# A change to a kernel

A Trainium2 kernel in Tile. Each change is traced through the code before it is run; then its result is given, and at the end why.

## The inputs

From the reference program:

~~~python
D_MODEL = 2048
BATCH = 1
SEQ = 256
DEPTH = 1
CHUNK = 64
MEM_LEN = 256
D_MIX = D_MODEL
D_POOL = D_MIX // 2
POOL_WINDOWS = (2, 4, 8, 16)
N_POOL_GROUPS = len(POOL_WINDOWS)
POOL_GROUP = D_POOL // N_POOL_GROUPS
D_GLA = D_MIX - D_POOL
GLA_HEADS = 4
GLA_DV = D_GLA // GLA_HEADS
GLA_DK = GLA_DV // 2
D_GLA_K = GLA_HEADS * GLA_DK
GLA_GATE_RANK = 16
GLA_GATE_TEMP = 16.0
XATTN_HEADS = 4
XATTN_HEAD_DIM = D_MODEL // XATTN_HEADS
D_FF = ((8 * D_MODEL // 3 + 255) // 256) * 256
RMS_EPS = 1e-6
IN_SPLITS = (D_POOL,
             D_POOL + D_GLA_K,
             D_POOL + 2 * D_GLA_K,
             D_POOL + 2 * D_GLA_K + D_GLA,
             D_POOL + 2 * D_GLA_K + 2 * D_GLA)
IN_COLS = D_POOL + 2 * D_GLA_K + 2 * D_GLA + GLA_GATE_RANK
kernel_name = "hymba_pool_gla_macaron_memxattn"
_drawn_inputs = setup_inputs
def setup_inputs(seed: int = 0) -> dict:
    key = jax.random.key(seed)
    ks = jax.random.split(key, 32)
    def dense(k, shape, fan_in):
        return jax.random.normal(k, shape, jnp.float32) * (fan_in ** -0.5)
    def gain(k, shape):
        return 1.0 + 0.02 * jax.random.normal(k, shape, jnp.float32)
    L = DEPTH
    return {
        "x": jax.random.normal(ks[0], (BATCH, SEQ, D_MODEL), jnp.float32),
        "mem": jax.random.normal(ks[1], (BATCH, MEM_LEN, D_MODEL), jnp.float32),
        "ffn1_norm": gain(ks[2], (L, D_MODEL)),
        "ffn1_w_gate": dense(ks[3], (L, D_MODEL, D_FF), D_MODEL),
        "ffn1_w_up": dense(ks[4], (L, D_MODEL, D_FF), D_MODEL),
        "ffn1_w_down": dense(ks[5], (L, D_FF, D_MODEL), D_FF),
        "mix_norm": gain(ks[6], (L, D_MODEL)),
        "w_in": dense(ks[7], (L, D_MODEL, IN_COLS), D_MODEL),
        "pool_w": dense(ks[8], (L, N_POOL_GROUPS, POOL_GROUP, POOL_GROUP), POOL_GROUP),
        "pool_scale": 1.0 + 0.1 * jax.random.normal(ks[9], (L, D_POOL), jnp.float32),
        "gla_w_a2": dense(ks[10], (L, GLA_GATE_RANK, D_GLA_K), GLA_GATE_RANK),
        "gla_b_a": 0.1 * jax.random.normal(ks[11], (L, D_GLA_K), jnp.float32),
        "gla_head_norm": gain(ks[12], (L, D_GLA)),
        "w_out": dense(ks[13], (L, D_MIX, D_MODEL), D_MIX),
        "xattn_norm": gain(ks[14], (L, D_MODEL)),
        "mem_norm": gain(ks[15], (L, D_MODEL)),
        "xattn_w_q": dense(ks[16], (L, D_MODEL, D_MODEL), D_MODEL),
        "xattn_w_kv": dense(ks[17], (L, D_MODEL, 2 * D_MODEL), D_MODEL),
        "xattn_w_o": dense(ks[18], (L, D_MODEL, D_MODEL), D_MODEL),
        "ffn2_norm": gain(ks[19], (L, D_MODEL)),
        "ffn2_w_gate": dense(ks[20], (L, D_MODEL, D_FF), D_MODEL),
        "ffn2_w_up": dense(ks[21], (L, D_MODEL, D_FF), D_MODEL),
        "ffn2_w_down": dense(ks[22], (L, D_FF, D_MODEL), D_FF),
        "final_norm": gain(ks[23], (D_MODEL,)),
    }
def setup_inputs(seed=0):
    import zlib
    import numpy as np
    out = dict(_drawn_inputs(seed))
    spreads = {}
    factors = {'ffn1_norm': 5.649,
     'mix_norm': 3.272,
     'gla_b_a': 3.692,
     'gla_head_norm': 8.0,
     'xattn_norm': 8.0,
     'mem_norm': 8.0,
     'ffn2_norm': 21.445,
     'final_norm': 8.263}
    for name, (base, spread) in spreads.items():
        noise = np.random.default_rng([zlib.crc32(name.encode()), seed]).standard_normal(out[name].shape)
        drawn = base * np.exp(spread * noise) if base else spread * noise
        out[name] = __import__('jax').numpy.asarray(drawn.astype(out[name].dtype))
    for name, factor in factors.items():
        out[name] = (out[name] * factor).astype(out[name].dtype)
    return out
~~~

## The kernel

This version passes the check below. Parts that the changes do not touch are left out, as marked.

~~~python
from contextlib import ExitStack
import concourse.bass as bass
import concourse.tile as tile
from concourse import mybir
from concourse.masks import make_identity
F32 = mybir.dt.float32
F32R = mybir.dt.float32r
AF = mybir.ActivationFunctionType
ALU = mybir.AluOpType
AX = mybir.AxisListType
PSUM = bass.MemoryType.PSUM
P = 128
D = 2048
S = 256
M = 256
FF = 5632
KT = D // P
NB = 512
CH = 64
H = 4
DK = 128
DV = 256
EPS = 1e-6
XHD = D // H
WINDOWS = (2, 4, 8, 16)
PAD = 16
G_FFN1, G_MIX, G_X, G_MEM, G_FFN2, G_PS, G_HN, G_BA, G_END = 0, 16, 32, 48, 64, 80, 88, 96, 100
class Stream:
    AHEAD = 2
    RAW = 3
    FIRST = 4
    def __init__(self):
        self.items = []
        self.units = []
        self.pending = []
    def _flush(self):
        due = [f for n, f in self.pending if n <= 0]
        self.pending = [(n, f) for n, f in self.pending if n > 0]
        self.items += [(None, f) for f in due]
    def op(self, f, after=0):
        self.pending.append((after, f))
        self._flush()
    def unit(self, load, f, split=None, prepare=None):
        self.items.append((len(self.units), f))
        self.units.append((load, split, prepare))
        self.pending = [(n - 1, h) for n, h in self.pending]
        self._flush()
    def emit(self, load, prepare, split):
        done, w, late = -1, {}, []
        for u, f in self.items:
            if u is None:
                f()
                continue
            ahead = 1 if u < self.FIRST else self.AHEAD
            while done < min(u + ahead, len(self.units) - 1):
                done += 1
                while late:
                    late.pop(0)()
                if done + 1 < len(self.units):
                    prepare(done + 1, self.units[done + 1][2])
                w[done], rest = split(done, self.units[done][1])
                def finish(done=done, rest=rest):
                    if rest:
                        rest()
                    if done + self.RAW < len(self.units):
                        load(done + self.RAW)
                if rest:
                    late.append(finish)
                else:
                    finish()
            f(*w.pop(u))
def build(ctx, tc, I, out):
    nc = tc.nc
    st = Stream()
    head = ctx.enter_context(tc.tile_pool(name="head", bufs=1))
    main = ctx.enter_context(tc.tile_pool(name="main", bufs=1))
    wpool = ctx.enter_context(tc.tile_pool(name="wpool", bufs=1))
    const = ctx.enter_context(tc.tile_pool(name="const", bufs=1))
    tmp = ctx.enter_context(tc.tile_pool(name="tmp", bufs=1))
    psum = ctx.enter_context(tc.tile_pool(name="psum", bufs=4, space=PSUM))
    scope = {"stack": None}
    def open_scope(name):
        def f():
            scope["stack"] = ExitStack()
            scope["pool"] = scope["stack"].enter_context(
                tc.tile_pool(name=name, bufs=1, reuse_waits="tile")
            )
        return f
    def close_scope():
        scope["stack"].close()
        scope["stack"] = None
    def ptile(name):
        return psum.tile([P, 2, NB], F32, tag="ps", name=name)
    def four(ps):
        return ps.rearrange("p a (b c) -> p (a b) c", c=S)
    cnt = [0]
    def uid(s):
        cnt[0] += 1
        return f"{s}{cnt[0]}"
    def ctile():
        return scope["pool"].tile([P, 2, S], F32, tag="c", name=uid("c"), bufs=2)
    def ttile():
        return scope["pool"].tile([P, 2, S], F32, tag="t", name=uid("t"), bufs=3)
    LINE = 32
    def whole_lines(pool, shape, dt, tag, name, bufs=1):
        n = 1
        for s in shape[1:]:
            n *= s
        t = pool.tile([shape[0], -(-n // LINE) * LINE], dt, tag=tag, name=name, bufs=bufs)[:, :n]
        if len(shape) == 3:
            t = t.rearrange("p (a b) -> p a b", b=shape[2])
        elif len(shape) == 4:
            t = t.rearrange("p (a b c) -> p a b c", b=shape[2], c=shape[3])
        return t
    def ctl(name, shape):
        return whole_lines(const, shape, F32, name, name)
    ident = head.tile([P, P], F32, tag="ident", name="ident")
    make_identity(nc, ident)
    ones = const.tile([P, P], F32, tag="ones", name="ones")
    nc.vector.memset(ones, 1.0)
    invc = ctl("invc", [P, PAD])
    for t in range(PAD):
        nc.gpsimd.memset(invc[:, t : t + 1], 1.0 / (t + 1))
    gains = ctl("gains", [P, G_END])
    Rcol = ctl("Rcol", [P, 2])
    Rm = ctl("Rm", [P, 2])
    ss = ctl("ss", [P, 2, 8])
    sums = ctl("sums", [P, 2])
    chain = ctl("chain", [P, 2, 8])
    dram = ctx.enter_context(tc.tile_pool(name="dram", bufs=1, space=bass.MemoryType.DRAM))
    X = [dram.tile([S, 2 * NB], F32, tag=f"X{b}", name=f"X{b}") for b in range(2)]
    xs = main.tile([P, KT, 2, S], F32R, tag="xs", name="xs")
    ys = main.tile([P, KT, 2, S], F32R, tag="ys", name="ys")
    def gcol(i):
        return gains[:, i : i + 1]
    def bc(r, n=2):
        return r.unsqueeze(1).to_broadcast([P, n, r.shape[1]])
    def f32(ap):
        return ap.bitcast(F32)
    def rsqrt(dst, sums, n, w):
        v, r = chain[:, 0, :w], chain[:, 1, :w]
        nc.vector.tensor_scalar(
            out=v, in0=sums, scalar1=0.25 / n, scalar2=0.25 * EPS, op0=ALU.mult, op1=ALU.add
        )
        nc.scalar.activation(r, v, AF.Sqrt)
        nc.vector.reciprocal(out=dst, in_=r)
        if w == 1:
            nc.vector.tensor_scalar(
                out=v, in0=v, scalar1=dst, scalar2=r, op0=ALU.mult, op1=ALU.add
            )
        else:
            nc.vector.tensor_tensor(out=v, in0=v, in1=dst, op=ALU.mult)
            nc.vector.tensor_tensor(out=v, in0=v, in1=r, op=ALU.add)
        nc.vector.reciprocal(out=dst, in_=v)
    def diagonal(col):
        d = scope["pool"].tile([P, P], F32, tag="diag", name=uid("diag"), bufs=4)
        nc.vector.tensor_scalar_mul(d, ident, col)
        return d
    def spread(ps, t, d):
        nc.tensor.matmul(ps[:, t * P : (t + 1) * P], ones, d, start=True, stop=True)
    def split_scaled(dst, kt, src, scale):
        hi = nc.scalar.activation(dst[:, kt, 0, :], src, AF.Copy, scale=scale)
        nc.vector.scalar_tensor_tensor(
            out=dst[:, kt, 1, :], in0=src, scalar=scale, in1=f32(dst[:, kt, 0, :]),
            op0=ALU.mult, op1=ALU.subtract,
        )
        return hi
    def split(hi, lo, src):
        nc.scalar.copy(hi, src)
        nc.vector.tensor_tensor(out=lo, in0=src, in1=f32(hi), op=ALU.subtract)
    def split_pair(dst, kt, src):
        split(dst[:, kt : kt + 2, 0, :], dst[:, kt : kt + 2, 1, :], src)
    def row_squares(src, c):
        for h in range(2):
            j = tmp.tile([P, S], F32, tag="j", name=uid("j"), bufs=2)
            nc.scalar.activation(j, src[h], AF.Square, accum_out=ss[:, h, c : c + 1])
    diag, rows = {}, {}
    def finish_norm(n, spread_too=True):
        nc.vector.tensor_reduce(out=sums, in_=ss[:, :, :n], axis=AX.X, op=ALU.add)
        rsqrt(Rcol, sums, D, 2)
        if spread_too:
            diag["R"] = [diagonal(Rcol[:, t : t + 1]) for t in range(2)]
    def spread_norm():
        ps = ptile(uid("ps"))
        for t in range(2):
            spread(ps[:, 0, :], t, diag["R"][t])
        R = rows["R"] = scope["pool"].tile([P, S], F32, tag="R", name=uid("R"))
        nc.vector.tensor_copy(R, ps[:, 0, :S])
    def joined(ps, dst, scale=None):
        c = ctile()
        nc.scalar.copy(c, ps[:, :, S:])
        nc.vector.tensor_tensor(out=dst, in0=ps[:, :, :S], in1=c, op=ALU.add)
        if scale is not None:
            nc.vector.tensor_tensor(out=dst, in0=dst, in1=bc(scale), op=ALU.mult)
    def block_a(srcs, act, evict, delays=(0, 1)):
        n_k = 4 * len(srcs)
        held = {}
        def unit(gi):
            def fn(wh, wl):
                if gi == 0:
                    held["ps"] = [ptile(uid("pa")) for _ in range(2)]
                wh, wl = (w.rearrange("p (k n) -> p k n", n=NB) for w in (wh, wl))
                for kk in range(4):
                    k = 4 * gi + kk
                    last = k == n_k - 1
                    a = act[:, k]
                    for n in range(4):
                        ps = held["ps"][n // 2][:, n % 2, :]
                        cols = slice(n * P, (n + 1) * P)
                        parts = [(ps, wh[:, kk, cols], a.rearrange("p a b -> p (a b)")),
                                 (ps[:, S:], wl[:, kk, cols], a[:, 0, :])]
                        if last:
                            parts.reverse()
                        for i, (o, w, x) in enumerate(parts):
                            nc.tensor.matmul(
                                o, w, x, start=k == 0 and i == 0, stop=last and i == 1
                            )
            return fn
        for gi, src in enumerate(srcs):
            st.unit(src, unit(gi))
        for p in range(2):
            st.op(lambda p=p: evict(p, held["ps"][p]), delays[p])
    def products(ps, act, k, h, wh, wl, first, last):
        tok = slice(h * P, (h + 1) * P)
        parts = [(act[:, k, 0, tok], wh), (act[:, k, 0, tok], wl), (act[:, k, 1, tok], wh)]
        for i, (a, w) in enumerate(parts):
            nc.tensor.matmul(ps, a, w, start=first and i == 0, stop=last and i == 2)
    def block_t(srcs, act, evict, delays=(0, 0)):
        n_k = 2 * len(srcs)
        held = {}
        def unit(gi):
            def fn(wh, wl):
                if gi == 0:
                    held["ps"] = [ptile(uid("pt")) for _ in range(2)]
                wh, wl = (w.rearrange("p (k j n) -> p k j n", j=2, n=NB) for w in (wh, wl))
                for j in range(2):
                    for kk in range(2):
                        k = 2 * gi + kk
                        for h in range(2):
                            products(held["ps"][j][:, h, :], act, k, h, wh[:, kk, j], wl[:, kk, j],
                                     k == 0, k == n_k - 1)
            return fn
# ... lines 243 to 246 left out
    def part_sums(act, ext, i, g):
        t = scope["pool"].tile([P, 4 * NB], F32, tag="T", name=uid("T"))
# ... lines 249 to 262 left out
    def add_weights(u, raw):
        t = scope["pool"].tile([P, 4 * NB], F32, tag="T", name=f"T{u}")
        w = raw.rearrange("p (b n) -> p b n", n=NB)
        v = t.rearrange("p (b n) -> p b n", n=NB)
        nc.vector.tensor_tensor(
            out=v[:, 0:2], in0=w[:, 1:3], in1=w[:, 0:1].to_broadcast([P, 2, NB]), op=ALU.add
        )
        nc.vector.tensor_tensor(out=v[:, 2], in0=v[:, 0], in1=w[:, 2], op=ALU.add)
        nc.vector.tensor_tensor(out=v[:, 3], in0=v[:, 2], in1=w[:, 3], op=ALU.add)
        return t
    def split_seven(u, raw, t):
        th, tl = (
            wpool.tile([P, 4 * NB], F32R, tag=n, name=f"{n}{u}", bufs=st.AHEAD + 1)
# ... lines 276 to 279 left out
        if True:
            r = [
                scope["pool"].tile([P, 3 * NB], F32R, tag=n, name=f"{n}{u}", bufs=2)
# ... lines 283 to 287 left out
    def seven(banks, act, ext, i, g, first, later, weights):
# ... lines 289 to 300 left out
        for n in order:
            (a, b), wh, wl = table[n]
            for j, (x, w) in enumerate(((a, wh), (a, wl), (b, wh))):
                nc.tensor.matmul(
                    banks[n], x, w, start=first and j == 0,
                    stop=not later and n in ("P1", "P5", "P6", "P7") and j == 2,
                )
    def block_s(srcs, act, ext, pairs, evict, delays=(0, 0)):
        held, n = {}, len(srcs)
        def open_banks():
            a, b, c, d = (ptile(uid("pt")) for _ in range(4))
            held["ps"] = (d, c)
            held["parts"] = (a, b)
            held["banks"] = {
                "P1": a[:, 0], "P6": a[:, 1], "P7": b[:, 0], "P5": b[:, 1],
                "P2": c[:, 0], "P4": c[:, 1], "P3": d[:, 0],
            }
        def unit_s(g):
            def fn(weights):
                if g == pairs[0]:
                    open_banks()
                seven(held["banks"], act, ext, pairs.index(g), g, g == pairs[0], g != pairs[-1],
                      weights)
            return fn
        def unit_p(g):
            def fn(wh, wl):
                wh, wl = (w.rearrange("p (k j n) -> p k j n", j=2, n=NB) for w in (wh, wl))
                for j in (1, 0):
                    for h in range(2):
                        for kk in range(2):
                            fresh = (j, h) == (0, 1) and g == min(set(range(n)) - set(pairs)) and kk == 0
                            products(held["ps"][j][:, h, :], act, 2 * g + kk, h, wh[:, kk, j],
                                     wl[:, kk, j], fresh, g == n - 1 and kk == 1)
            return fn
        def combine():
            e = held["e"] = scope["pool"].tile([P, 4, NB], F32, tag="sg", name=uid("sg"), bufs=2)
            a, b = held["parts"]
            nc.scalar.copy(e[:, 0], a[:, 0])
            nc.vector.tensor_tensor(out=e[:, 3], in0=a[:, 1], in1=e[:, 0], op=ALU.add)
            nc.vector.tensor_tensor(
                out=e[:, 1:3], in0=b, in1=e[:, 3:4].to_broadcast([P, 2, NB]), op=ALU.add
            )
            nc.vector.tensor_tensor(out=e[:, 3], in0=b[:, 1], in1=e[:, 1], op=ALU.add)
        def join(j):
            e = held["e"][:, 0:2] if j else held["e"][:, 2:4]
            nc.vector.tensor_tensor(
                out=e, in0=held["ps"][j], in1=e, op=ALU.add if j else ALU.subtract
            )
            evict(j, e)
# ... lines 350 to 360 left out
        held = {}
        def unit(gi):
            def fn(wh, wl):
                if gi == 0:
                    held["ps"] = ptile(uid("pb"))
                wh, wl = (w.rearrange("p (k n) -> p k n", n=NB) for w in (wh, wl))
                for kk in range(4):
                    k = 4 * gi + kk
                    for h in range(2):
                        products(held["ps"][:, h, :], act, k, h, wh[:, kk], wl[:, kk],
                                 k == 0, k == n_k - 1)
            return fn
# ... lines 373 to 375 left out
    def wload(dst, w, k0, n, n0, cols=NB):
        nc.sync.dma_start(
            dst, w[k0 * P : (k0 + n) * P, n0 : n0 + cols].rearrange("(k p) n -> p k n", p=P)
        )
    def wblock(w, n0, k0=0, nk=KT):
        def src(k):
            return lambda raw: wload(raw.rearrange("p (k n) -> p k n", n=NB), w, k, 4, n0)
        return [src(k0 + k) for k in range(0, nk, 4)]
# ... lines 384 to 386 left out
            def load(raw):
                raw = raw.rearrange("p (k n) -> p k n", n=2 * NB)
                if len(loaded) < 3:
                    for kk in range(2):
                        parts = (0, NB) if not loaded else (0,)
                        for c in parts:
                            n = 2 * NB // len(parts)
                            wload(raw[:, kk : kk + 1, c : c + n], w, k + kk, 1, n0 + c, n)
                            next(first_loads, None)
                else:
                    wload(raw, w, k, 2, n0, 2 * NB)
                loaded.append(1)
            return load
        return [src(k0 + k) for k in range(0, nk, 2)]
    def wtwo(wa, wb, n0, k0=0, nk=KT):
        def src(k):
            def load(raw):
                raw = raw.rearrange("p (k j n) -> p k j n", j=2, n=NB)
                for j, w in enumerate((wa, wb)):
                    wload(raw[:, :, j, :], w, k, 2, n0)
            return load
        return [src(k0 + k) for k in range(0, nk, 2)]
    def gain_columns(names, queue):
        t = rows["gain"] = scope["pool"].tile([P, P], F32, tag="gain", name=uid("gain"), bufs=2)
        nc.vector.memset(t, 0.0)
        for name, at, n in names:
            queue.dma_start(t[at : at + n, :], I[name].rearrange("o (k p) -> (o k) p", p=P))
    def turn_gains(lo, hi):
        ps = ptile(uid("pgain"))
        nc.tensor.transpose(ps[:, 0, :P], rows["gain"], ident)
        nc.vector.tensor_copy(gains[:, lo:hi], ps[:, 0, lo:hi])
    xrows = {}
    def x_tile(b):
        xrows[b] = scope["pool"].tile([P, 2, 2 * NB], F32, tag="sg", name=uid("x"), bufs=2)
        return xrows[b]
    def load_x(c):
        b = c // 4
        if c % 4 == 0:
            x_tile(b)
        at = (c % 4) * S
        nc.sync.dma_start(
            xrows[b][:, :, at : at + S],
            I["x"][0].rearrange("(h p) d -> p h d", p=P)[:, :, c * S : (c + 1) * S],
        )
    def first_load_order():
        for c in range(1, 8):
            load_x(c)
            yield
    first_loads = first_load_order()
    def x_cols(c, n):
        b = c // (2 * NB)
        return xrows[b][:, :, c - b * 2 * NB : c - b * 2 * NB + n]
    def x_chunk(c):
        v = ptile(uid("px"))[:, 0, :].rearrange("p (a b) -> p a b", a=2)
        k = 2 * c
        for j in range(2):
            for h in range(2):
                nc.tensor.transpose(
                    v[:, j, h * P : (h + 1) * P], x_cols((k + j) * P, P)[:, h], ident
                )
        for j in range(2):
            rows["hi", c] = split_scaled(xs, k + j, v[:, j, :], gcol(G_FFN1 + k + j))
    def x_squares(c):
        with tc.issue_after(rows["hi", c].ins):
            row_squares([x_cols(c * S, S)[:, h] for h in range(2)], c)
    def more_gains():
        gain_columns(
            [("mix_norm", G_MIX, 16), ("xattn_norm", G_X, 16), ("mem_norm", G_MEM, 16),
             ("ffn2_norm", G_FFN2, 16), ("pool_scale", G_PS, 8), ("gla_head_norm", G_HN, 8),
             ("gla_b_a", G_BA, 4)], nc.sync,
        )
    def fetch_x(b, src=None):
        t = x_tile(b)
        for h in range(2):
            rows_h = slice(h * P, (h + 1) * P)
            nc.sync.dma_start(
                t[:, h], X[b][rows_h, :] if src is None else src[rows_h, b * 2 * NB : (b + 1) * 2 * NB]
            )
    def store_x(b):
        for h in range(2):
            nc.sync.dma_start(X[b][h * P : (h + 1) * P, :], xrows[b][:, h])
    def residual(scale, b):
        def evict(j, ps):
            x = x_cols((2 * b + j) * NB, NB)
            nc.vector.scalar_tensor_tensor(
                out=x, in0=ps, scalar=scale, in1=x, op0=ALU.mult, op1=ALU.add
            )
            if j:
                store_x(b)
        return evict
    def fold(c, gain):
        v = four(ptile(uid("px")))
        x = x_cols(c * NB, NB)
        for j in range(4):
            for h in range(2):
                nc.tensor.transpose(
                    v[:, j, h * P : (h + 1) * P], x[:, h, j * P : (j + 1) * P], ident
                )
        for j in range(4):
            split_scaled(xs, 4 * c + j, v[:, j, :], gcol(gain + 4 * c + j))
        for h in range(2):
            q = tmp.tile([P, NB], F32, tag="j", name=uid("j"), bufs=2)
            nc.scalar.activation(q, x[:, h], AF.Square, accum_out=ss[:, h, c : c + 1])
    def into_x(w, act, scale, gain=None, k0=0, nk=KT, spread_too=True, src=None):
        for b in range(2):
            st.op(lambda b=b: fetch_x(b, src), 2)
            block_t(wwide(w, b * 2 * NB, k0, nk), act, residual(scale, b))
            if gain is not None:
                for j in range(2):
                    st.op(lambda c=2 * b + j: fold(c, gain), 1)
        if gain is not None:
            st.op(lambda: finish_norm(4, spread_too), 2)
            if spread_too:
                st.op(spread_norm, 3)
    FF_PARTS = ((0, 4), (4, 4), (8, 3))
    PAIRS = (0, 2, 4)
    def pair_sums(g, delay):
        def f():
            if g == PAIRS[0]:
                rows["xe"] = scope["pool"].tile(
                    [P, len(PAIRS), 2, 4, P], F32R, tag="xe", name=uid("xe")
                )
            part_sums(xs, rows["xe"], PAIRS.index(g), g)
        st.op(f, delay)
    class Ext:
        def __getitem__(self, i):
            return rows["xe"][i]
    def ffn(wg, wu, wd, down):
        gate = {}
        def hidden():
            e = scope["pool"].tile([P, 4, NB], F32, tag="sg", name=uid("sg"), bufs=2)
            return {0: e[:, 2:4], 1: e[:, 0:2]}
        def ev_gate(j, c, fresh):
            if fresh and fresh == 1 + j:
                gate["new"] = hidden()
            g = gate["new"][j] if fresh else c
            gate[j] = g
            for h in range(2):
                nc.scalar.activation(g[:, h, :], c[:, h, :], AF.Silu, scale=Rcol[:, h : h + 1])
        def ev_up(j, c):
            g = gate[j]
            for h in range(2):
                nc.vector.scalar_tensor_tensor(
                    out=g[:, h, :], in0=c[:, h, :], scalar=Rcol[:, h : h + 1], in1=g[:, h, :],
                    op0=ALU.mult, op1=ALU.mult,
                )
        def turn(g, k):
            v = four(ptile(uid("ph")))
            for i in range(4):
                for h in range(2):
                    nc.tensor.transpose(
                        v[:, i, h * P : (h + 1) * P], g[:, h, i * P : (i + 1) * P], ident
                    )
            split(ys[:, k : k + 4, 0, :], ys[:, k : k + 4, 1, :], v)
        for lo, n in FF_PARTS:
            for b in range(0, n - 1, 2):
                n0 = (lo + b) * NB
                if lo == b == 0:
                    block_t(wwide(wg, n0), xs, lambda j, ps: ev_gate(j, ps, 1))
                else:
                    block_s(wwide(wg, n0), xs, Ext(), PAIRS, lambda j, c: ev_gate(j, c, 0))
                block_s(wwide(wu, n0), xs, Ext(), PAIRS, ev_up)
                held = {}
                st.op(lambda held=held: held.update(gate))
                wait = PAIRS[-1] + 2 if b + 2 < n - 1 else 1
                for j in range(2):
                    st.op(lambda j=j, b=b, held=held: turn(held[j], 4 * (b + j)), wait)
            if n % 2:
                def both(j, ps):
                    if j:
                        ev_up(0, ps)
                    else:
                        ev_gate(0, ps, 1)
                block_t(wtwo(wg, wu, (lo + n - 1) * NB), xs, both)
                st.op(lambda n=n: turn(gate[0], 4 * (n - 1)), 1)
            down(wd, 4 * lo, 4 * n, lo + n == FF // NB)
    st.op(lambda: turn_gains(0, G_MIX))
    for c in range(8):
        st.op(lambda c=c: x_chunk(c), c - 1)
    for c in range(8):
        st.op(lambda c=c: x_squares(c), 6)
    st.op(lambda: finish_norm(8, False), 7)
    st.op(more_gains, 8)
    st.op(lambda: turn_gains(G_MIX, G_END), 20)
    def down_first(wd, k0, nk, last):
        into_x(wd, ys, 0.5, G_MIX if last else None, k0, nk, src=None if k0 else I["x"][0])
    for g in PAIRS:
        pair_sums(g, 5)
    ffn(I["ffn1_w_gate"][0], I["ffn1_w_up"][0], I["ffn1_w_down"][0], down_first)
    st.op(close_scope, 1)
    st.op(open_scope("s_mix"), 1)
    w_in = I["w_in"][0]
    mix = {}
    def mt(name, shape, tag=None, bufs=1):
        t = whole_lines(scope["pool"], shape, F32, tag or name, uid(name), bufs)
        mix[name] = t
        return t
    def mixer_constants():
        keep = mt("keep", [P, S])
        nc.gpsimd.memset(keep, 1.0)
        for c in range(S // CH):
            nc.gpsimd.memset(keep[:, c * CH : c * CH + 1], 0.0)
        wa2 = mt("wa2", [32, H * DK])
        for i in range(2):
            nc.sync.dma_start(wa2[16 * i : 16 * i + 16, :], I["gla_w_a2"][0])
    st.op(mixer_constants, 2)
    def m4():
        return scope["pool"].tile([P, 2 * 2 * (S + PAD)], F32, tag="m4", name=uid("m4"), bufs=3)
    def as_pad(t):
        return t[:, : 2 * (S + PAD)].rearrange("p (a b) -> p a b", a=2)
    def as_four(t):
        return t[:, : 4 * S].rearrange("p (a b) -> p a b", a=4)
    def ev_pool(b):
        def evict(p, ps):
            g = 2 * b + p
            w = WINDOWS[g]
            u, s0, s1 = (as_pad(m4()) for _ in range(3))
            L = S + PAD
            nc.gpsimd.memset(u[:, :, :PAD], 0.0)
            joined(ps, u[:, :, PAD:], rows["R"])
            src, dst, other, n = u, s0, s1, 1
            while n < w:
                lo = 2 * n - 1
                nc.vector.tensor_tensor(
                    out=dst[:, :, lo:L], in0=src[:, :, lo:L], in1=src[:, :, lo - n : L - n], op=ALU.add
                )
                src, dst, other, n = dst, other, dst, 2 * n
            nc.vector.scalar_tensor_tensor(
                out=src[:, :, PAD : PAD + w - 1], in0=src[:, :, PAD : PAD + w - 1], scalar=float(w),
                in1=bc(invc[:, : w - 1]), op0=ALU.mult, op1=ALU.mult,
            )
            nc.vector.scalar_tensor_tensor(
                out=src[:, :, PAD:], in0=src[:, :, PAD:], scalar=1.0 / w, in1=u[:, :, PAD:],
                op0=ALU.mult, op1=ALU.subtract,
            )
            split_pair(ys, 8 + 2 * g, src[:, :, PAD:])
        return evict
    def load_pool(raw):
        nc.sync.dma_start(
            raw.rearrange("p (g t d) -> p g t d", g=4, t=2),
            I["pool_w"][0].rearrange("g (t p) d -> p g t d", p=P),
        )
    def pool_unit(wh, wl):
        wh, wl = (w.rearrange("p (g t d) -> p g t d", g=4, t=2) for w in (wh, wl))
        for g in range(4):
            ps = ptile(uid("pp"))
            for dt in range(2):
                parts = [(w, ct, a) for ct in range(2) for w, a in ((wh, 0), (wl, 0), (wh, 1))]
                for n, (w, ct, a) in enumerate(parts):
                    nc.tensor.matmul(
                        ps[:, dt, :S], w[:, g, ct, dt * P : (dt + 1) * P],
                        ys[:, 8 + 2 * g + ct, a, :], start=n == 0, stop=n == 5,
                    )
            mix["pp", g] = ps
    def pool_out(g):
        for dt in range(2):
            split_scaled(ys, 2 * g + dt, mix["pp", g][:, dt, :S], gcol(G_PS + 2 * g + dt))
    def load_a(raw):
        nc.sync.dma_start(
            raw[:, : KT * 16].rearrange("p (k c) -> p k c", c=16),
            w_in[:, 8 * NB :].rearrange("(k p) c -> p k c", p=P),
        )
    def split_a(w, raw):
        src = raw[:, : KT * 16].rearrange("p (k c) -> p k c", c=16)
        v = w.rearrange("p (k c) -> p k c", c=P)
        nc.vector.tensor_scalar_mul(v, bc(ident, KT), 0.0)
        split(v[:, :, 0:16], v[:, :, 16:32], src)
    def a_unit(w):
        ps = mix["pa"] = ptile(uid("pa"))
        w = w.rearrange("p (k c) -> p k c", c=P)
        for k in range(KT):
            nc.tensor.matmul(
                ps[:, 0, :], w[:, k, :], xs[:, k].rearrange("p a b -> p (a b)"),
                start=k == 0, stop=k == KT - 1,
            )
    def ev_a():
        ps = mix["pa"]
        c = ctile()
        t = mt("aT", [32, S])
        nc.scalar.copy(c[:32, 0, :], ps[:32, 0, S:])
        nc.vector.tensor_tensor(out=t, in0=ps[:32, 0, :S], in1=c[:32, 0, :], op=ALU.add)
        nc.vector.tensor_tensor(out=t, in0=t, in1=rows["R"][:32, :], op=ALU.mult)
    def decay():
        v = four(ptile(uid("pz")))
        for h in range(H):
            nc.tensor.matmul(
                v[:, h, :], mix["wa2"][:, h * DK : (h + 1) * DK], mix["aT"], start=True, stop=True
            )
        z, e, cum = (as_four(m4()) for _ in range(3))
        for h in range(H):
            nc.scalar.activation(z[:, h, :], v[:, h, :], AF.Identity, bias=gcol(G_BA + h))
        nc.scalar.activation(e, z, AF.Abs)
        nc.scalar.activation(e, e, AF.Exp, scale=-1.0)
        nc.scalar.activation(e, e, AF.Ln, bias=1.0)
        nc.vector.scalar_tensor_tensor(
            out=z, in0=z, scalar=0.0, in1=e, op0=ALU.min, op1=ALU.subtract
        )
        for h in range(H):
            nc.vector.tensor_tensor_scan(
                out=cum[:, h, :], data0=mix["keep"], data1=z[:, h, :], initial=0.0,
# ... lines 687 to 689 left out
        E = mt("E", [P, 4 * 4])
# ... lines 691 to 700 left out
        F = mt("F", [P, 3, 4])
# ... lines 702 to 704 left out
    def ev_q(p, ps):
        if p == 0:
            mt("q", [P, H, S])
        q = mix["q"][:, 2 * p : 2 * p + 2, :]
        joined(ps, q)
        nc.vector.scalar_tensor_tensor(
            out=q, in0=q, scalar=DK ** -0.5, in1=bc(rows["R"]), op0=ALU.mult, op1=ALU.mult
        )
    def ev_k(p, ps):
        if p == 0:
            mt("k", [P, H, S])
        k = mix["k"][:, 2 * p : 2 * p + 2, :]
        joined(ps, k)
        nc.vector.tensor_tensor(out=k, in0=k, in1=mix["e"][:, 2 * p : 2 * p + 2, :], op=ALU.mult)
# ... lines 719 to 727 left out
        st.op(lambda g=g: pool_out(g))
    def ev_v(b):
        def evict(ps):
            if b == 0:
                mt("v", [P, 2, 2 * NB])
                s = mt("ST", [P, 2, S])
                nc.gpsimd.memset(s[64:128, 0, 0:CH], 0.0)
                nc.gpsimd.memset(s[64:128, 1, 2 * CH : 3 * CH], 0.0)
            for h in range(2):
                nc.scalar.activation(
                    mix["v"][:, h, b * NB : (b + 1) * NB], ps[:, h, :], AF.Copy, scale=Rcol[:, h : h + 1]
                )
        return evict
    def scores(h):
# ... lines 742 to 744 left out
        QD = m4()
        at = (0, 3 * CH, 5 * CH)
# ... lines 747 to 754 left out
        ps = ptile(uid("pq"))
        for j in range(4):
            part = slice((j % 2) * CH, (j % 2 + 1) * CH)
            rhs = QD[:, at[j] + j * CH : at[j] + S] if j < 3 else q[:, 3 * CH :]
            nc.tensor.matmul(
                ps[part, j // 2, j * CH : S], kd[:, j * CH : (j + 1) * CH], rhs, start=True, stop=True
            )
        s = mix["ST"]
# ... lines 763 to 765 left out
    def attend(h):
        s, v = mix["ST"], mix["v"]
        po = ptile(uid("po"))
        for vt in range(2):
            col = h * DV + vt * P
            nc.tensor.matmul(
                po[:, vt, :S], v[:, 0, col : col + P], s[:, 0, :], start=True, stop=False
            )
            nc.tensor.matmul(
                po[:, vt, 2 * CH : S], v[:, 1, col : col + P], s[:, 1, 2 * CH :], start=False, stop=True
            )
        if h % 2 == 0:
# ... lines 778 to 782 left out
    def head_squares(h):
        sq = mix["osq", h]
        nc.vector.tensor_tensor(out=sq[:, 0, :], in0=sq[:, 0, :], in1=sq[:, 1, :], op=ALU.add)
    def head_norms(b):
        pn = ptile(uid("pn"))
        for i in range(2):
            sq = mix["osq", 2 * b + i]
            for t in range(2):
                nc.tensor.matmul(
                    pn[:, 0, 2 * i + t : 2 * i + t + 1], sq[:, 0, t * P : (t + 1) * P],
                    ones[:, 0:1], start=True, stop=True,
                )
        r = mt("r", [P, 4])
        rsqrt(r, pn[:, 0, :4], DV, 4)
        mix["diag"] = [diagonal(r[:, i : i + 1]) for i in range(4)]
    def head_scale(b):
        ps = ptile(uid("ps"))
        for i in range(4):
            spread(ps[:, i // 2, :], i % 2, mix["diag"][i])
        for i in range(2):
            oz = mix["oz", b][:, 2 * i : 2 * i + 2, :]
            nc.vector.tensor_tensor(out=oz, in0=oz, in1=bc(ps[:, i, :S]), op=ALU.mult)
    def ev_g(b):
        def evict(p, ps):
            h = 2 * b + p
            t = ttile()
            joined(ps, t, rows["R"])
            nc.scalar.activation(t, t, AF.Silu)
            for vt in range(2):
                nc.vector.scalar_tensor_tensor(
                    out=t[:, vt, :], in0=mix["oz", b][:, 2 * p + vt, :], scalar=gcol(G_HN + 2 * h + vt),
                    in1=t[:, vt, :], op0=ALU.mult, op1=ALU.mult,
                )
            split_pair(ys, 8 + 2 * h, t)
# ... lines 817 to 824 left out
        st.op(lambda b=b: head_norms(b), 4)
        st.op(lambda b=b: head_scale(b), 5)
# ... lines 827 to 829 left out
    st.op(open_scope("s_x"), 1)
    xa = {}
    def xt(name, shape, dt=F32, tag=None, bufs=1):
        t = whole_lines(scope["pool"], shape, dt, tag or name, uid(name), bufs)
        xa[name] = t
        return t
    def mem_in():
        for h in range(2):
            t = xt(f"mem{h}", [P, D], tag="kv", bufs=2)
            nc.sync.dma_start(t, I["mem"][0, h * P : (h + 1) * P, :])
    def mem_norm():
        for c in range(8):
            row_squares([xa[f"mem{h}"][:, c * S : (c + 1) * S] for h in range(2)], c)
        nc.vector.tensor_reduce(out=sums, in_=ss, axis=AX.X, op=ALU.add)
        rsqrt(Rm, sums, D, 2)
        for h in range(2):
            nc.vector.tensor_scalar_mul(xa[f"mem{h}"], xa[f"mem{h}"], Rm[:, h : h + 1])
    def mem_fold(c):
        v = four(ptile(uid("tm")))
        for j in range(4):
            for h in range(2):
                nc.tensor.transpose(
                    v[:, j, h * P : (h + 1) * P],
                    xa[f"mem{h}"][:, c * NB + j * P : c * NB + (j + 1) * P], ident,
                )
        for j in range(4):
            split_scaled(xs, 4 * c + j, v[:, j, :], gcol(G_MEM + 4 * c + j))
    st.op(mem_in, 2)
    st.op(mem_norm, 6)
    into_x(I["w_out"][0], ys, 1.0, G_X)
    w_q, w_kv, w_o = I["xattn_w_q"][0], I["xattn_w_kv"][0], I["xattn_w_o"][0]
    def ev_Q(h):
        def evict(p, ps):
            t = ttile()
            joined(ps, t, rows["R"])
            split_pair(ys, 4 * h + 2 * p, t)
        return evict
    def ev_K(p, ps):
        if p == 0:
            xt("K", [P, 4, 2, M], F32R, tag="kv", bufs=2)
        t = ttile()
        joined(ps, t)
        split_pair(xa["K"], 2 * p, t)
    def ev_V(ps):
        V = xt("V", [P, 2, 2, XHD], F32R, tag="kv", bufs=2)
        split(V[:, :, 0, :], V[:, :, 1, :], ps)
    def logits(h):
        ps = ptile(uid("pl"))
        for t in range(2):
            tok = slice(t * P, (t + 1) * P)
            parts = [(d, a, b) for d in range(4) for a, b in ((0, 0), (0, 1), (1, 0))]
            for i, (d, a, b) in enumerate(parts):
                nc.tensor.matmul(
                    ps[:, t, :M], ys[:, 4 * h + d, a, tok], xa["K"][:, d, b, :],
                    start=i == 0, stop=i == 11,
                )
        scale = XHD ** -0.5
        nm, sm = xt("nm", [P, 2]), xt("sm", [P, 2])
        nc.vector.tensor_reduce(out=nm, in_=ps[:, :, :M], axis=AX.X, op=ALU.max)
        nc.vector.tensor_scalar_mul(nm, nm, -scale)
        pr = xt("P", [P, 2, M])
        for t in range(2):
            nc.scalar.activation(
                pr[:, t, :], ps[:, t, :M], AF.Exp, scale=scale, bias=nm[:, t : t + 1],
                accum_out=sm[:, t : t + 1],
            )
        nc.vector.reciprocal(out=sm, in_=sm)
        for t in range(2):
            nc.vector.tensor_scalar_mul(pr[:, t, :], pr[:, t, :], sm[:, t : t + 1])
    def probs(h):
        ps = ptile(uid("pt"))
        for mtile in range(2):
            for t in range(2):
                nc.tensor.transpose(
                    ps[:, mtile, t * P : (t + 1) * P], xa["P"][:, t, mtile * P : (mtile + 1) * P], ident
                )
        PT = xt("PT", [P, 2, 2, S], F32R)
        split(PT[:, :, 0, :], PT[:, :, 1, :], ps[:, :, :S])
    def values(h):
        for p in range(2):
            ps = ptile(uid("pv"))
            for d in range(2):
                col = slice((2 * p + d) * P, (2 * p + d + 1) * P)
                parts = [(m, a, b) for m in range(2) for a, b in ((0, 0), (0, 1), (1, 0))]
                for i, (m, a, b) in enumerate(parts):
                    nc.tensor.matmul(
                        ps[:, d, :S], xa["V"][:, m, a, col], xa["PT"][:, m, b, :],
                        start=i == 0, stop=i == 5,
                    )
            split_pair(ys, 4 * h + 2 * p, ps[:, :, :S])
    for h in range(H):
        if h == H - 1:
            for c in range(4):
                st.op(lambda c=c: mem_fold(c), c + 2)
        block_a(wblock(w_q, h * NB), xs, ev_Q(h))
    for h in range(H):
        block_a(wblock(w_kv, h * NB), xs, ev_K)
        st.op(lambda h=h: logits(h), 2)
        st.op(lambda h=h: probs(h), 3)
        block_b(wblock(w_kv, D + h * NB), xs, ev_V)
        st.op(lambda h=h: values(h), 1)
    into_x(w_o, ys, 1.0, G_FFN2, spread_too=False)
    st.op(close_scope, 1)
    st.op(open_scope("s_ffn2"), 1)
    fin = {}
    def last_gain():
        fin["gB"] = scope["pool"].tile([P, D], F32, tag="T", name="gB")
        nc.sync.dma_start(fin["gB"], I["final_norm"].partition_broadcast(P))
    def down_last(wd, k0, nk, last):
        if last:
            down_end(wd, k0, nk)
        else:
            into_x(wd, ys, 0.5, None, k0, nk)
    def down_end(wd, k0, nk):
        acc_ps, kept = {}, []
        def mm(b, k, h, wh, wl):
            wh, wl = (w.rearrange("p (k j n) -> p k j n", j=2, n=NB) for w in (wh, wl))
            for j in range(2):
                nb = 2 * b + j
                if nb not in acc_ps:
                    acc_ps[nb] = ptile(uid("pe"))
                for kk in range(2):
                    products(acc_ps[nb][:, h, :], ys, k + kk, h, wh[:, kk, j], wl[:, kk, j],
                             k + kk == 0, k + kk == nk - 1)
                if k == nk - 2:
                    end_evict(nb, h)
        def unit(b, k):
            def fn(wh, wl):
                for h in range(2):
                    mm(b, k, h, wh, wl)
            return fn
        def end_unit(b):
            def fn(wh, wl):
                kept.append((wh, wl))
                mm(b, nk - 2, 0, wh, wl)
            return fn
        def end_evict(nb, h):
            cols = slice(nb * NB, (nb + 1) * NB)
            if h == 0:
                t = scope["pool"].tile([P, 3 * NB], F32, tag=("xh", "xl")[nb % 2], name=uid("O"), bufs=2)
                fin[nb] = t[:, : 2 * NB].rearrange("p (h n) -> p h n", h=2)
            xn, o = x_cols(nb * NB, NB)[:, h], fin[nb][:, h]
            nc.vector.scalar_tensor_tensor(
                out=xn, in0=acc_ps[nb][:, h, :], scalar=0.5, in1=xn, op0=ALU.mult, op1=ALU.add
            )
            nc.scalar.activation(o, xn, AF.Square, accum_out=ss[:, h, nb : nb + 1])
            if nb < 3 or h == 0:
                nc.gpsimd.tensor_tensor(out=o, in0=xn, in1=fin["gB"][:, cols], op=ALU.mult)
        def row_factor(h):
            nc.vector.tensor_reduce(out=sums[:, h : h + 1], in_=ss[:, h, :4], axis=AX.X, op=ALU.add)
            rsqrt(Rcol[:, h : h + 1], sums[:, h : h + 1], D, 1)
        def finish(h, c, engine=None):
            cols = slice(c * NB, (c + 1) * NB)
            x, o, r = fin[c][:, h], x_cols(c * NB, NB)[:, h], Rcol[:, h : h + 1]
            if h == 1 and c == 3:
                nc.vector.scalar_tensor_tensor(
                    out=o, in0=o, scalar=r, in1=fin["gB"][:, cols], op0=ALU.mult, op1=ALU.mult
                )
            elif engine is nc.scalar:
                nc.scalar.activation(o, x, AF.Copy, scale=r)
            else:
                nc.vector.tensor_scalar_mul(o, x, r)
            nc.sync.dma_start(out[0, h * P : (h + 1) * P, cols], o)
        def second_half():
            row_factor(0)
            finish(0, 0, nc.scalar)
            finish(0, 3)
            mm(0, nk - 2, 1, *kept[0])
            finish(0, 1, nc.scalar)
            finish(0, 2)
            mm(1, nk - 2, 1, *kept[1])
            row_factor(1)
            for c in range(4):
                finish(1, c, nc.scalar if c == 1 else None)
        def ready_sqrt():
            tc.keep_in_program_order(nc.scalar.activation(sums, Rcol, AF.Sqrt))
        st.op(ready_sqrt, 8)
        st.op(last_gain, 2)
        for b in range(2):
            st.op(lambda b=b: fetch_x(b), 1 + 2 * b)
        for b in range(2):
            for i, src in enumerate(wwide(wd, b * 2 * NB, k0, nk - 2)):
                st.unit(src, unit(b, 2 * i))
        for b in range(2):
            st.unit(wwide(wd, b * 2 * NB, k0 + nk - 2, 2)[0], end_unit(b))
        st.op(second_half)
    for n, g in enumerate(PAIRS):
        pair_sums(g, 3 + n)
    ffn(I["ffn2_w_gate"][0], I["ffn2_w_up"][0], I["ffn2_w_down"][0], down_last)
    st.op(close_scope)
    raws, summed = {}, {}
    def prepare(u, f):
        if f:
            summed[u] = f(u, raws[u])
    def load(u):
        raws[u] = wpool.tile([P, 4 * NB], F32, tag="raw", name=f"raw{u}", bufs=st.RAW)
        st.units[u][0](raws[u])
    def split_unit(u, own):
        raw = raws.pop(u)
        if own is split_seven:
            return split_seven(u, raw, summed.pop(u))
        parts = [
            wpool.tile([P, 4 * NB], F32R, tag=t, name=f"{t}{u}", bufs=st.AHEAD + 1)
            for t in (("wh",) if own else ("wh", "wl"))
        ]
        if own:
            own(parts[0], raw)
            return parts, None
        hi, lo = parts
        step = {0: NB, 1: 2 * NB, 2: 2 * NB}.get(u, 4 * NB)
        for c in range(0, 4 * NB, step):
            part = slice(c, c + step)
            split(hi[:, part], lo[:, part], raw[:, part])
        return (hi, lo), None
    open_scope("s_ffn1")()
    load_x(0)
    gain_columns([("ffn1_norm", G_FFN1, 16)], nc.scalar)
    for u in range(st.RAW):
        load(u)
    st.emit(load, prepare, split_unit)
_INS = ['x', 'mem', 'ffn1_norm', 'ffn1_w_gate', 'ffn1_w_up', 'ffn1_w_down', 'mix_norm', 'w_in',
# ... lines 1051 to 1053 left out
_OUT = (1, S, D)
def program(shapes):
    import concourse.bacc as _bacc
    nc = _bacc.Bacc("TRN2", target_bir_lowering=False, num_devices=1)
    args = {
        name: nc.dram_tensor(f"in_{name}", shapes[name], F32, kind="ExternalInput").ap()
        for name in _INS
    }
    out = nc.dram_tensor("out", _OUT, F32, kind="ExternalOutput").ap()
    with tile.TileContext(nc, schedule_with_timeline_sim=True) as tc, ExitStack() as ctx:
        build(ctx, tc, args, out)
    return nc
def kernel(**inputs):
    import numpy as _np
    from concourse.bass_utils import run_bass_kernel_spmd as _run
    arrays = {f"in_{name}": _np.ascontiguousarray(inputs[name]) for name in _INS}
    nc = program({name: arrays[f"in_{name}"].shape for name in _INS})
    r = _run(nc, [arrays], core_ids=[0])
    return r.results[0]["out"]
~~~

## The check

Each version is built for the chip and then run in the instruction-level simulator with its race detector on. The run must end, and the outputs must be finite and agree with the reference within bounds. A version can fail by a data race, a semaphore race, a deadlock, NaN or inf, wrong values, a read of memory that it has not written, or a refusal by the build. The simulator fills memory that was never written with NaN and refuses most reads of bytes that still belong to an earlier tile. Tile gives a tile its slot at its first write; tiles of one tag take their slots in the order in which the code first writes them, while other ready work may be reordered; a deadlock over slots is found when the kernel is built. The race detector takes semaphore waits and drains, with what follows from them, as order. Queue order serves between TensorE's matmuls and transposes, except in the row-tile case below; on another engine it does not order a compute instruction's write after an earlier compute instruction's read, whatever the distance. It also counts as data races, when nothing orders them, two engines on one PSUM bank and 32-partition quadrant, reads included; two matmuls from different row tiles of one tiling mode into one bank and quadrant; and two Pool instructions in which different Q7 cores both read or both write the same 16 partitions, the cores being counted from each operand's start partition. A wait on an engine's compute instruction covers its earlier compute instructions. Most reads of SBUF or PSUM bytes last written under another tensor's name are refused, padding included.

## Change 1, to the kernel above

~~~diff
--- before.py
+++ after.py
@@ -69,8 +69,24 @@
                 else:
                     finish()
             f(*w.pop(u))
+class Ordered:
+    def __init__(self, tc, engine):
+        self.tc, self.engine = tc, engine
+    def __getattr__(self, name):
+        f = getattr(self.engine, name)
+        def call(*args, **kw):
+            return self.tc.keep_in_program_order(f(*args, **kw))
+        return call
+class Engines:
+    def __init__(self, tc):
+        self.nc, self.ordered = tc.nc, False
+        self.pinned = {n: Ordered(tc, getattr(tc.nc, n)) for n in ("vector", "scalar")}
+    def __getattr__(self, name):
+        if name in ("vector", "scalar") and self.ordered:
+            return self.pinned[name]
+        return getattr(self.nc, name)
 def build(ctx, tc, I, out):
-    nc = tc.nc
+    nc = Engines(tc)
     st = Stream()
     head = ctx.enter_context(tc.tile_pool(name="head", bufs=1))
     main = ctx.enter_context(tc.tile_pool(name="main", bufs=1))
@@ -115,7 +131,7 @@
     def ctl(name, shape):
         return whole_lines(const, shape, F32, name, name)
     ident = head.tile([P, P], F32, tag="ident", name="ident")
-    make_identity(nc, ident)
+    make_identity(tc.nc, ident)
     ones = const.tile([P, P], F32, tag="ones", name="ones")
     nc.vector.memset(ones, 1.0)
     invc = ctl("invc", [P, PAD])
@@ -511,8 +527,13 @@
     class Ext:
         def __getitem__(self, i):
             return rows["xe"][i]
+    def ordered(on):
+        def f():
+            nc.ordered = on
+        return f
     def ffn(wg, wu, wd, down):
         gate = {}
+        st.op(ordered(True), 8)
         def hidden():
             e = scope["pool"].tile([P, 4, NB], F32, tag="sg", name=uid("sg"), bufs=2)
             return {0: e[:, 2:4], 1: e[:, 0:2]}
@@ -573,6 +594,7 @@
     for g in PAIRS:
         pair_sums(g, 5)
     ffn(I["ffn1_w_gate"][0], I["ffn1_w_up"][0], I["ffn1_w_down"][0], down_first)
+    st.op(ordered(False))
     st.op(close_scope, 1)
     st.op(open_scope("s_mix"), 1)
     w_in = I["w_in"][0]
@@ -937,6 +959,7 @@
         nc.sync.dma_start(fin["gB"], I["final_norm"].partition_broadcast(P))
     def down_last(wd, k0, nk, last):
         if last:
+            st.op(ordered(False), 2)
             down_end(wd, k0, nk)
         else:
             into_x(wd, ys, 0.5, None, k0, nk)
~~~

### Trace

1. The hunks, in diff order.
   - Hunk 1 adds `Ordered` and `Engines`. While `ordered` is true, every vector and scalar call goes through `tc.keep_in_program_order`.
   - Hunk 2 calls `make_identity(tc.nc, ident)`.
   - Hunk 3 adds `ordered(on)` and `st.op(ordered(True), 8)` at the start of `ffn`.
   - Hunk 4 adds `st.op(ordered(False))` after ffn1.
   - Hunk 5 adds `st.op(ordered(False), 2)` before `down_end`.
   - No shape, tag, index or explicit semaphore changes. What changes is the order on two engines.

2. Wrapper mechanics. `__getattr__` runs only for missing names, and `self.nc`, `self.ordered` and `self.pinned` are set in `__init__`. `nc.tensor`, `nc.sync` and `nc.gpsimd` fall through to the real object. Could a lost return value break something? The only one used is `rows["hi", c].ins`, made in `x_chunk` after at most 6 units (delay 6) and read in `x_squares` (delay 6). Both run before the switch at 8, so the raw instruction is stored. `engine is nc.scalar` in `finish` compares values fetched in one state, with the flag off. This closes.

3. When is the flag on? `unit` decrements each pending count and flushes those at zero. `ordered(True)` with 8 is registered before ffn1's first unit, so it fires after unit 7. `more_gains` (8) was registered earlier and runs just before it. The evictions of the first `block_t` follow with the flag on. It stays on until the end of ffn1's last block. In ffn2 it turns on after 8 units and off two units into `down_end`. `ready_sqrt` (8) then sees the plain scalar engine, so nothing is wrapped twice.

4. What pinning can break. A tile gets its slot at its first write, in code order per tag. If a new tile's writer waits for a slot whose last reader stands later in the code, unpinned work can be reordered so that this reader goes first. With pinned vector instructions on both sides it cannot. The question for each tag is whether such an inversion exists in the pinned span.

5. Tag `T` (one slot). `prepare(done + 1)` writes T before `split(done)`. Would two seven-product units in a row collide? `PAIRS` is 0, 2, 4 of eight, so they are never adjacent, and `late` is emptied before the next `prepare`. `part_sums` in ffn1 runs after unit 4, while T8 is prepared when `done` becomes 7, at item 5. In ffn2 the sums run after units B+2, B+3 and B+4, and the prepare is at B+5. There is no inversion.

6. Tags `raw`, `wh`, `wl`, `xh` and `xl`.
   - At item u the split is of u+2. Slots u, u+1 and u+2 are live in three buffers, and f(u-1) is already in the code.
   - `load(done + 3)` follows the split that finishes reading raw[done].
   - `xh` and `xl` hold two: u and u+2 for seven units, and u+4 comes after f(u).
   - The bodies of `split_seven` and `seven` are partly left out. The printed order raises nothing against them.

7. Tag `sg` (two slots). The first gate block takes `hidden()` once the early x tiles have been read. The up block's `combine` takes the other slot and frees it in `join`. The next gate block's `combine` again makes two live, with `turn` reading the hidden one after 6 units. The next `combine` is a block later. `fetch_x` comes 2 units into the down block, after `turn` at 1. This closes too.

8. Tag `ps` has four slots of [P, 2, 512] fp32, 4 KiB or two banks each, so 16 KiB, all eight banks. `open_banks` takes all four: `a, b, c, d = (ptile(uid("pt")) for _ in range(4))`. Which ops create a PSUM tile in the middle of a `block_s`?
   - `turn` uses `wait = PAIRS[-1] + 2`, that is 6 units. The parts a and b cannot be complete before the seven unit g=4, the fifth unit. `combine`'s scheduling line is left out, but a place before `turn` is possible. No finding rests on it.
   - `st.op(lambda: turn_gains(G_MIX, G_END), 20)` is the other one.

9. Place `turn_gains` by count. `wwide` yields one unit per two k tiles, 8 for nk=16. Units 0–7 are gate b=0 (`block_t`), 8–15 are up b=0 (`block_s`), 16–23 are gate b=2 (`block_s`). Delay 20, registered before unit 0, fires after unit 19. That is inside the third block, after g=3.

10. Slots at that point.
    - Unit 16 called `open_banks`, and its `seven` call passes `first` true. `unit_p` starts only d[:,1] as `fresh` and otherwise accumulates onto banks of c and d that `seven` began. So c and d are held until the joins after unit 23.
    - a and b collect P1, P6, P7 and P5 for pairs 0, 2 and 4, units 16, 18 and 20. They are read in `combine`, which must follow unit 20's products.
    - Hence all four slots are held when `pgain`'s first write, the transpose, comes up.

11. Unpinned, this resolves. Unit 20's matmuls open no new `ps` tile and may go ahead of the transpose. `combine` may go ahead of `nc.vector.tensor_copy(gains[:, lo:hi], ps[:, 0, lo:hi])`. a or b is then released, and the transpose runs.

12. Pinned, follow the edges. The copy is a vector call made with the flag on since unit 7, and so are `combine`'s `tensor_tensor` calls, such as `nc.vector.tensor_tensor(out=e[:, 3], in0=a[:, 1], ...)`. The copy stands first in code.
    - copy → transpose (data)
    - transpose → release of a `ps` slot
    - release of a → combine's vector read of a[:, 1]
    - that read → the copy (program order)

    Releasing b needs `in0=b`, also a pinned vector call. Releasing c or d needs `join`'s vector read, later still. The vector splits of later units stand behind the copy too. No slot can come free by another route, so the cycle is closed.

13. Could the flag or another slot rescue it? `ordered(False)` comes only after all of ffn1. The previous up block's four tiles had to be released for `open_banks` to be written, and first writes within a tag go in code order, so `pgain` cannot take a slot before a to d. The cycle stands.

14. ffn2 has no `turn_gains`. Its pinned span shows only the `turn` question of step 8. No new bytes are read, no operand changes, and the added order creates no unordered access.

15. Weighed: the change only adds order, so races, NaN and wrong values are unlikely. The cycle of step 12 rests on printed counts and on pinned instructions really keeping their order among themselves. It should be met on every schedule, and found when the slots are assigned in the build. The forecast is a deadlock.

Verdict before the run: it deadlocks (chance of passing: 8 in 100).

### Result

The version deadlocked.

~~~text
DeadlockException: Deadlock detected!
Tile pgain46_965 (needed by I-966, InstMatmult from kernel.py::432) is waiting for a slot of tag 'ps' of pool 'psum' (bufs=4); all of that tag's slots are held by pt42_845, pt43_846, pt44_847, pt45_848.
Tile raw25_972 (needed by I-973, InstDMACopy from kernel.py::393) is waiting for a slot of tag 'raw' of pool 'wpool' (bufs=3); all of that tag's slots are held by raw22_878, raw23_912, raw24_939.
If the tiles on a line above must be live at the same time, raise bufs= for their tag or give some of them another tag.
  line 1093, in kernel: nc = program({name: arrays[f"in_{name}"].shape for name in _INS})
  line 1086, in program: with tile.TileContext(nc, schedule_with_timeline_sim=True) as tc, ExitStack() as ctx:
~~~

## Trying a fix

Steps 9 to 12 found this: `pgain46_965`, wanted by I-966, is the late gain turn, and `pt42_845` to `pt45_848` are the third block's four banks. `raw25_972` is stuck behind the same pinned order. A repair must place that turn where fewer `ps` slots are held.

~~~diff
--- before.py
+++ after.py
@@ -589,5 +589,5 @@
     st.op(lambda: finish_norm(8, False), 7)
     st.op(more_gains, 8)
-    st.op(lambda: turn_gains(G_MIX, G_END), 20)
+    st.op(lambda: turn_gains(G_MIX, G_END), 36)
     def down_first(wd, k0, nk, last):
         into_x(wd, ys, 0.5, G_MIX if last else None, k0, nk, src=None if k0 else I["x"][0])
~~~

Delay 36 fires after unit 35, inside the first down block (units 32 to 39), whose `block_t` holds two `ps` slots; the `turn` tiles after unit 32 are read earlier in code. The `G_MIX` columns are first needed at the last down block, and the gain tile's scope is still open. The remaining risk is `turn` after 6 units: `combine` likely precedes it, but its scheduling line is left out. Chance of passing: 85 in 100.

The patched version passed the check.

The run confirms that the cycle is gone and that `turn` after 6 units deadlocks nothing; it was not on a chip. Moving the turn cures the fault and keeps all pinning, but the gain tile stays live 16 units longer. "four banks" should read four tiles of two banks each. "A repair must" is too strong.

## Why change 1 failed

The rule is that a tile's first write waits for a slot, so where the instruction that frees the slot is pinned on the same engine as a writer or reader of the new tile, it has to stand before that one in the code. The slot rule comes from the check's text, the pinning from `keep_in_program_order`. Before the change, `combine` could go ahead of the gain copy and free a slot.

On a chip. The build stops while the instructions are being ordered, so no program exists and nothing reaches a chip.

On a chip. The build stops while the instructions are being ordered, so no program exists and nothing reaches a chip.

The trace in hindsight. The forecast was right, and by the real cause. Step 12 decided it, on the counts of steps 9 and 10, and these hold. Step 6 found nothing against `raw`, and the message's second line is a consequence: `raw25` waits for the slot of `raw22`, and the vector read of `raw22` in the split of unit 22 stands behind the pinned gain copy. Step 8's doubt about `turn` is settled: its wait is still 6 in the patched version, and no deadlock follows there. Steps 6 and 8 leaned on left-out lines. Step 2's "The only one used" is false: `ready_sqrt` also passes on a returned instruction, but the flag is off there, as step 3 says.

To carry over. When a change pins engines to program order, find each op that opens a tile of a full tag, and check that a slot for it can come free without any instruction that stands, on a pinned engine, behind a writer or reader of the new tile.
